# A change to a kernel

A Trainium2 kernel in Tile. Each change is traced through the code before it is run; then its result is given, and at the end why.

## The inputs

From the reference program:

~~~python
D_MODEL = 1024
BATCH = 1
SEQ = 512
DEPTH = 2
GRID_W = 64
CTX_LEN = 256
HEAD_DIM = 64
N_Q_HEADS = 8
N_KV_HEADS = 2
ATTN_WIDTH = N_Q_HEADS * HEAD_DIM
KV_WIDTH = 2 * N_KV_HEADS * HEAD_DIM
CONV_CH = D_MODEL - ATTN_WIDTH
CONF_K = 31
ROPE_AXIS_DIM = HEAD_DIM // 2
ROPE_THETA = 10000.0
Q_BLOCK = 128
EVEN_IN = ATTN_WIDTH + KV_WIDTH + 2 * CONV_CH
SC_K = 3
N_EXPERTS = 16
EC_CAPACITY = 2
EXPERT_FF = 1024
N_MOD = 6
EPS = 1e-6
N_EVEN = (DEPTH + 1) // 2
N_ODD = DEPTH // 2
kernel_name = "hybrid_attn_conformer_shortconv_ec_moe_dit"
_drawn_inputs = setup_inputs
def setup_inputs(seed: int = 0) -> dict:
    key = jax.random.key(seed)
    ks = iter(jax.random.split(key, 32))
    def nrm(shape, s):
        return jax.random.normal(next(ks), shape, jnp.float32) * s
    def gain(shape):
        return 1.0 + nrm(shape, 0.1)
    L, D, E, F = DEPTH, D_MODEL, N_EXPERTS, EXPERT_FF
    return {
        "x": nrm((BATCH, SEQ, D), 1.0),
        "c": nrm((BATCH, D), 1.0),
        "ctx": nrm((BATCH, CTX_LEN, D), 1.0),
        "c_ctx": nrm((D,), 1.0),
        "ada_w": nrm((L, D, N_MOD * D), 0.5 * D ** -0.5),
        "ada_b": nrm((L, N_MOD * D), 0.1),
        "norm1_g": gain((L, D)),
        "norm2_g": gain((L, D)),
        "ev_w_in": nrm((N_EVEN, D, EVEN_IN), D ** -0.5),
        "ev_q_g": gain((N_EVEN, HEAD_DIM)),
        "ev_k_g": gain((N_EVEN, HEAD_DIM)),
        "ev_conv_w": nrm((N_EVEN, CONF_K, CONV_CH), CONF_K ** -0.5),
        "ev_conv_b": nrm((N_EVEN, CONV_CH), 0.02),
        "ev_ln_g": gain((N_EVEN, CONV_CH)),
        "ev_ln_b": nrm((N_EVEN, CONV_CH), 0.02),
        "ev_w_out": nrm((N_EVEN, ATTN_WIDTH + CONV_CH, D), (ATTN_WIDTH + CONV_CH) ** -0.5),
        "sc_w_in": nrm((N_ODD, D, 3 * D), D ** -0.5),
        "sc_conv_w": nrm((N_ODD, SC_K, D), SC_K ** -0.5),
        "sc_w_out": nrm((N_ODD, D, D), D ** -0.5),
        "moe_w_r": nrm((L, D, E), D ** -0.5),
        "moe_w_gate": nrm((L, E, D, F), D ** -0.5),
        "moe_w_up": nrm((L, E, D, F), D ** -0.5),
        "moe_w_down": nrm((L, E, F, D), F ** -0.5),
        "final_g": gain((D,)),
    }
def setup_inputs(seed=0):
    import zlib
    import numpy as np
    out = dict(_drawn_inputs(seed))
    spreads = {}
    factors = {'ctx': 5.438,
     'ev_q_g': 8.0,
     'ev_k_g': 8.0,
     'ev_conv_b': 8.0,
     'ev_ln_g': 2.944,
     'ev_ln_b': 8.0}
    for name, (base, spread) in spreads.items():
        noise = np.random.default_rng([zlib.crc32(name.encode()), seed]).standard_normal(out[name].shape)
        drawn = base * np.exp(spread * noise) if base else spread * noise
        out[name] = jnp.asarray(drawn.astype(out[name].dtype))
    for name, factor in factors.items():
        out[name] = (out[name] * factor).astype(out[name].dtype)
    return out
~~~

## The kernel

This version passes the check below.

~~~python
from contextlib import ExitStack
import concourse.bass as bass
import concourse.tile as tile
from concourse import mybir
from concourse.masks import make_identity
from concourse._compat import with_exitstack
F32 = mybir.dt.float32
F32R = mybir.dt.float32r
I32 = mybir.dt.int32
U32 = mybir.dt.uint32
AF = mybir.ActivationFunctionType
OP = mybir.AluOpType
AX = mybir.AxisListType
D = 1024
S = 512
KD = D // 128
NT = S // 128
NCTX = 2
NE = 16
EPS = 1e-6
TAPS = 31
PADW = 544
@with_exitstack
def backbone(ctx, tc, x, c, cx, c_ctx, ada_w, ada_b, norm1_g, norm2_g, ev_w_in, ev_q_g, ev_k_g,
             ev_conv_w, ev_conv_b, ev_ln_g, ev_ln_b, ev_w_out, sc_w_in, sc_conv_w, sc_w_out,
             moe_w_r, moe_w_gate, moe_w_up, moe_w_down, final_g, rope_cos, rope_sin, out):
    nc = tc.nc
    pe, act, dve, pool = nc.tensor, nc.scalar, nc.vector, nc.gpsimd
    ctx.enter_context(tc.manual_schedule())
    keep = ctx.enter_context(tc.tile_pool(name="keep", bufs=1))
    ringp = ctx.enter_context(tc.tile_pool(name="ringp", bufs=4))
    bigp = ctx.enter_context(tc.tile_pool(name="bigp", bufs=9))
    wp = ctx.enter_context(tc.tile_pool(name="wp", bufs=3))
    tp = ctx.enter_context(tc.tile_pool(name="tp", bufs=11))
    pp = ctx.enter_context(tc.tile_pool(name="pp", bufs=5))
    sp = ctx.enter_context(tc.tile_pool(name="sp", bufs=4))
    psum = ctx.enter_context(tc.tile_pool(name="psum", bufs=1, space=bass.MemoryType.PSUM))
    cnt = [0]
    def nm(p):
        cnt[0] += 1
        return f"{p}{cnt[0]}"
    def T(shape, dt=F32):
        return tp.tile(shape, dt, tag="t", name=nm("t"))
    def BIG(shape, dt=F32):
        return bigp.tile(shape, dt, tag="big", name=nm("big"))
    def W(shape, dt=F32):
        return wp.tile(shape, dt, tag="w", name=nm("w"))
    def P3(shape, dt=F32):
        return pp.tile(shape, dt, tag="p", name=nm("p"))
    def C4(shape, dt=F32):
        return tp.tile(shape, dt, tag="t", name=nm("t"))
    def RING(shape):
        return ringp.tile(shape, F32, tag="ring", name=nm("ring"))
    slots = [0]
    def SLOT(shape):
        slots[0] += 1
        i = (slots[0] - 1) % 14
        return RING(shape) if i < 4 else W(shape) if i < 7 else BIG(shape)
    def PA(shape):
        return psum.tile(shape, F32, tag="pa", name=nm("pa"), bufs=2)
    def PB(shape):
        return psum.tile(shape, F32, tag="pb", name=nm("pb"), bufs=4)
    def SM(shape, dt=F32, tag="sm", bufs=24):
        return sp.tile(shape, dt, tag=tag, name=nm("sm"), bufs=bufs)
    def K(shape, name, dt=F32):
        return keep.tile(shape, dt, tag=name, name=name)
    def bcast_rows(src, n):
        return bass.AP(tensor=src.tensor, offset=src.offset, ap=[[0, 128], [1, n]])
    hall = K([128, NT, D], "hall")
    h = [hall[:, t] for t in range(NT)]
    for t in range(NT):
        nc.sync.dma_start(h[t], x[0, t * 128:(t + 1) * 128, :])
    va = T([128, 128])
    act.dma_start(va[0:96], ada_b.rearrange("l (j p) -> (l j) p", p=128))
    act.dma_start(va[96:112], norm1_g.rearrange("l (j p) -> (l j) p", p=128))
    act.dma_start(va[112:128], norm2_g.rearrange("l (j p) -> (l j) p", p=128))
    vb = T([128, 128])
    act.dma_start(vb[36:44], c.rearrange("l (j p) -> (l j) p", p=128))
    act.dma_start(vb[44:52], c_ctx.rearrange("(j p) -> j p", p=128))
    act.dma_start(vb[0:4], ev_conv_b.rearrange("l (j p) -> (l j) p", p=128))
    act.dma_start(vb[4:8], ev_ln_g.rearrange("l (j p) -> (l j) p", p=128))
    act.dma_start(vb[8:12], ev_ln_b.rearrange("l (j p) -> (l j) p", p=128))
    act.dma_start(vb[12:36], sc_conv_w.rearrange("l k (j p) -> (l k j) p", p=128))
    vc = T([128, 128])
    act.dma_start(vc[0:124], ev_conv_w.rearrange("l k (j p) -> (l k j) p", p=128))
    qkg = K([128, 128], "qkg")
    pool.dma_start(qkg[:, 0:64], bcast_rows(ev_q_g, 64))
    pool.dma_start(qkg[:, 64:128], bcast_rows(ev_k_g, 64))
    cst = K([128, 2, NT, 32], "cst")
    pool.dma_start(cst[:, 0], rope_cos.rearrange("(t p) f -> p t f", p=128))
    pool.dma_start(cst[:, 1], rope_sin.rearrange("(t p) f -> p t f", p=128))
    wr = K([128, 2, KD, NE], "wr")
    for l in range(2):
        pool.dma_start(wr[:, l], moe_w_r[l].rearrange("(k p) e -> p k e", p=128))
    wra = K([128, KD, 32], "wra")
    pool.memset(wra, 0.0)
    ident = K([128, 128], "ident")
    make_identity(nc, ident)
    ones = K([128, 128], "ones")
    dve.memset(ones, 1.0)
    G5 = K([128, D], "G5")
    iota = K([128, S], "iota")
    pool.iota(iota, pattern=[[1, S]], base=0, channel_multiplier=0, allow_small_or_imprecise_dtypes=True)
    def vec_T(src, n, name):
        p = PB([128, 128])
        pe.transpose(p[:, 0:n], src[0:n, :], ident[0:n, 0:n])
        dst = K([128, n], name)
        dve.tensor_copy(dst, p[:, 0:n])
        return dst
    vbT = vec_T(vb, 52, "vbT")
    vaT = vec_T(va, 128, "vaT")
    vcT = vec_T(vc, 124, "vcT")
    csil = K([128, KD, 32], "csil")
    dve.memset(csil, 0.0)
    act.activation(csil[:, :, 0], vbT[:, 36:44], AF.Silu)
    act.activation(csil[:, :, 1], vbT[:, 44:52], AF.Silu)
    mT = [[K([128, 48], f"mT{l}{b}") for b in range(2)] for l in range(2)]
    def ada_finish(l, r, ps):
        st = T([128, 4, 128])
        act.copy(st, ps.rearrange("p (a b) -> p a b", b=128))
        pt = PB([128, 4, 4, 32])
        for cb in range(4):
            pe.transpose(pt[:, cb], st[:, cb, :], ident)
        for b in range(2 if l == 0 and r == 0 else 1):
            dve.tensor_tensor(
                mT[l][b][:, r * 16:(r + 1) * 16].rearrange("p (g a) -> p a g", a=4),
                pt[:, :, :, b],
                vaT[:, l * 48 + r * 16:l * 48 + (r + 1) * 16].rearrange("p (g a) -> p a g", a=4),
                op=OP.add)
    def ada_chunk(l, r, k):
        w = RING([128, 2048])
        nc.sync.dma_start(w, ada_w[l, k * 128:(k + 1) * 128, r * 2048:(r + 1) * 2048])
        return w
    def ada_vec_steps(l, rounds):
        for r in rounds:
            acc = [C4([128, 512]) for _ in range(4)]
            for k in range(KD):
                w = ada_chunk(l, r, k)
                for g in range(4):
                    wg = w[:, g * 512:(g + 1) * 512]
                    if k == 0:
                        dve.tensor_scalar(acc[g], wg, csil[:, k, 0:1], None, op0=OP.mult)
                    else:
                        dve.scalar_tensor_tensor(acc[g], wg, csil[:, k, 0:1], acc[g], op0=OP.mult, op1=OP.add)
                yield
            yield
            ps = PB([128, 512])
            for g in range(4):
                pe.matmul(ps[32 * g:32 * g + 32, :], ones[:, 0:32], acc[g], start=True, stop=True,
                          tile_position=(0, 32 * g))
            ada_finish(l, r, ps)
    def ada_steps(jobs, ahead):
        ws = {}
        ps = None
        for i, (l, r, k) in enumerate(jobs):
            for n in range(i, min(i + ahead + 1, len(jobs))):
                if n not in ws:
                    ws[n] = ada_chunk(*jobs[n])
            w = ws.pop(i)
            if k == 0:
                ps = PB([128, 512])
            for g in range(4):
                pe.matmul(ps[32 * g:32 * g + 32, :], csil[:, k, :], w[:, g * 512:(g + 1) * 512],
                          start=(k == 0), stop=(k == KD - 1), tile_position=(0, 32 * g))
            if k == KD - 1:
                ada_finish(l, r, ps)
            yield
    def mod_scale(l, b, g0, s0, name):
        a = K([128, KD], name)
        dve.scalar_tensor_tensor(a, mT[l][b][:, s0 * 8:s0 * 8 + 8], 1.0, vaT[:, g0:g0 + 8],
                                 op0=OP.add, op1=OP.mult)
        return a
    def row_bcast(col, dst):
        for half in range(2):
            p = PB([128, 4, 128])
            for j in range(4):
                dg = T([128, 128])
                dve.tensor_scalar(dg, ident, col[:, half * 4 + j:half * 4 + j + 1], None, op0=OP.mult)
                pe.matmul(p[:, j], ones, dg, start=True, stop=True)
            act.copy(dst[half], p.rearrange("p a b -> p (a b)"))
    def gate_rows(l):
        G2 = [C4([128, 512]) for _ in range(2)]
        row_bcast(mT[l][0][:, 16:24], G2)
        return G2
    def router_setup(l):
        a2 = mod_scale(l, 0, 112 + l * 8, 4, f"a2_{l}")
        sh2 = mT[l][0][:, 24:32]
        for k in range(KD):
            pool.tensor_scalar(wra[:, k, 0:NE], wr[:, l, k], a2[:, k:k + 1], None, op0=OP.mult)
        pc = PB([128, NE])
        for k in range(KD):
            pe.matmul(pc, sh2[:, k:k + 1].to_broadcast([128, 128]), wr[:, l, k], start=(k == 0), stop=(k == KD - 1))
        cb = SM([128, NE])
        dve.tensor_copy(cb, pc)
        return a2, sh2, cb
    def newton(v, ss, inv, n):
        dve.tensor_scalar(v, ss, inv, EPS, op0=OP.mult, op1=OP.add)
        ii = SM([128, n], I32, tag=f"nt{n}", bufs=4)
        dve.tensor_scalar(ii, v.bitcast(I32), 1, None, op0=OP.logical_shift_right)
        y = SM([128, n], tag=f"nt{n}", bufs=4)
        dve.tensor_scalar(y.bitcast(I32), ii, -1.0, float(0x5F3759DF), op0=OP.mult, op1=OP.add)
        dve.tensor_scalar(v, v, -0.5, None, op0=OP.mult)
        t = SM([128, n], tag=f"nt{n}", bufs=4)
        for _ in range(3):
            dve.tensor_tensor(t, y, y, op=OP.mult)
            dve.tensor_tensor(t, t, v, op=OP.mult)
            dve.scalar_tensor_tensor(y, t, 1.5, y, op0=OP.add, op1=OP.mult)
        return y
    def rms_rstd(tiles):
        n = len(tiles)
        ss = SM([128, n])
        for i, a in enumerate(tiles):
            junk = PA([128, D])
            act.activation(junk, a, AF.Square, accum_out=ss[:, i:i + 1])
        v = SM([128, n], tag=f"nt{n}", bufs=4)
        return newton(v, ss, 1.0 / D, n)
    def normalise(tiles, dst):
        rstd = rms_rstd(tiles)
        for i, a in enumerate(tiles):
            dve.tensor_scalar(dst[i], a, rstd[:, i:i + 1], None, op0=OP.mult)
    def split(hi, lo, src):
        act.copy(hi, src)
        pool.tensor_tensor(lo, src, hi.bitcast(F32), op=OP.subtract)
    def norm_T(xr, n, a, sh, hi, lo, hook=None, ks=range(KD), lag=2):
        w = n * 128
        for k in ks:
            p = PB([128, w])
            for t in range(n):
                pe.transpose(p[:, t * 128:(t + 1) * 128], xr[t][:, k * 128:(k + 1) * 128], ident)
            f = T([128, w])
            act.activation(f, p, AF.Identity, scale=a[:, k:k + 1], bias=sh[:, k:k + 1])
            dve.tensor_copy(hi(k), f)
            (pool if k % 2 else dve).tensor_tensor(lo(k), f, hi(k).bitcast(F32), op=OP.subtract)
            if hook and k >= lag:
                hook(k - lag)
        if hook:
            for k in range(KD - lag, KD):
                hook(k)
    def mm3(o, terms, first=True, last=True):
        n = len(terms)
        for i, (ah, al, bh, bl) in enumerate(terms):
            pe.matmul(o, ah, bh, start=first and i == 0, stop=False)
            pe.matmul(o, ah, bl, start=False, stop=False)
            pe.matmul(o, al, bh, start=False, stop=last and i == n - 1)
    def load_piece(src, c0, slot=None):
        w = (slot or RING)([128, KD, 256])
        nc.sync.dma_start(w, src[:, c0:c0 + 256].rearrange("(k p) n -> p k n", p=128))
        return w
    def split_cols(w, j):
        hl = W([128, 2, KD, 128], F32R)
        split(hl[:, 0], hl[:, 1], w[:, :, j * 128:(j + 1) * 128])
        return hl[:, 0], hl[:, 1]
    def split_rows(w, kh):
        hl = W([128, 2, 4, 256], F32R)
        split(hl[:, 0], hl[:, 1], w[:, kh * 4:(kh + 1) * 4, :])
        return hl[:, 0], hl[:, 1]
    def run_units(units, ahead=2, done=None):
        done = done or {}
        for i in range(min(ahead, len(units))):
            if i not in done:
                done[i] = units[i][0]()
        for i, (_, run) in enumerate(units):
            if i + ahead < len(units):
                done[i + ahead] = units[i + ahead][0]()
            run(done.pop(i))
    def chan_mm(p, w, Hh, Hl, mid=None):
        for kh in range(2):
            mm3(p, [(w[0][:, k], w[1][:, k], Hh[k], Hl[k]) for k in range(kh * 4, kh * 4 + 4)],
                first=(kh == 0), last=(kh == 1))
            if kh == 0 and mid:
                mid()
    def tok_mm(p, w, kh, Zh, Zl, n, mid=None):
        for t in range(n):
            ts_ = slice(t * 128, (t + 1) * 128)
            mm3(p[:, t], [(Zh[kh * 4 + k][:, ts_], Zl[kh * 4 + k][:, ts_], w[0][:, k], w[1][:, k])
                          for k in range(4)], first=(kh == 0 and t % 2 == 0), last=(kh == 1 and t % 2 == 1))
    xr = [BIG([128, 2, D]) for _ in range(2)]
    xr1 = [xr[t // 2][:, t % 2] for t in range(NT)]
    normalise(h, xr1)
    for _ in ada_steps([(0, 0, k) for k in range(KD)], 0):
        pass
    adas = ada_steps([(0, r, k) for r in (1, 2) for k in range(KD)] + [(1, 0, k) for k in range(KD)], 2)
    def fill(n):
        for _ in range(n):
            next(adas, None)
    a1 = mod_scale(0, 0, 96, 1, "a1_0")
    ac = mod_scale(0, 1, 96, 1, "ac_0")
    win = ev_w_in[0]
    pu0 = load_piece(win, 768, BIG)
    pg0 = load_piece(win, 1280, BIG)
    hc = BIG([128, 2, D])
    nc.sync.dma_start(hc, cx[0].rearrange("(t p) d -> p t d", p=128))
    hch = [hc[:, t] for t in range(NCTX)]
    hnh = [BIG([128, 4, S], F32R) for _ in range(2)]
    hnl = [BIG([128, 4, S], F32R) for _ in range(2)]
    Hh = [hnh[k // 4][:, k % 4] for k in range(KD)]
    Hl = [hnl[k // 4][:, k % 4] for k in range(KD)]
    raws = {"u0": pu0, "g0": pg0}
    first = {}
    def first_mm(p, w):
        def f(k):
            mm3(p, [(w[0][:, k], w[1][:, k], Hh[k], Hl[k])], first=(k == 0), last=(k == KD - 1))
        return f
    first[0] = split_cols(raws["u0"], 0)
    first_p = PB([128, S])
    norm_T(xr1, NT, a1, mT[0][0][:, 0:8], lambda k: Hh[k], lambda k: Hl[k], first_mm(first_p, first[0]))
    gpads = [None] * 4
    accs = [None] * 4
    def conv_steps():
        for j in range(4):
            while gpads[j] is None:
                yield
            pair = [C4([128, S]), C4([128, S])]
            gp = gpads[j]
            accs[j] = pair[0]
            dve.tensor_scalar(pair[0], gp[:, 0:S], vcT[:, j:j + 1], vbT[:, j:j + 1], op0=OP.mult, op1=OP.add)
            dve.tensor_scalar(pair[1], gp[:, 1:1 + S], vcT[:, 4 + j:5 + j], None, op0=OP.mult)
            yield
            for k in range(2, TAPS):
                acc = pair[k % 2]
                dve.scalar_tensor_tensor(acc, gp[:, k:k + S], vcT[:, k * 4 + j:k * 4 + j + 1], acc,
                                         op0=OP.mult, op1=OP.add)
                yield
            dve.tensor_tensor(pair[0], pair[0], pair[1], op=OP.add)
            yield
    conv = conv_steps()
    def taps(n):
        for _ in range(n):
            next(conv, None)
    qt = BIG([128, NT, 512])
    kvt = BIG([128, NT + NCTX, 256])
    ck = {}
    def need(name, c0):
        def f():
            raws[name] = load_piece(win, c0)
        return f
    def glu_units(j):
        def run_u(w):
            if j == 0:
                ck["u"] = first_p
                return
            ck["u"] = PB([128, S])
            chan_mm(ck["u"], w, Hh, Hl)
        def run_g(w):
            psg = PB([128, S])
            chan_mm(psg, w, Hh, Hl)
            sg = T([128, S])
            act.activation(sg, psg, AF.Sigmoid)
            gp = gpads[j] = C4([128, PADW])
            pool.memset(gp[:, 0:15], 0.0)
            pool.memset(gp[:, 15 + S:PADW], 0.0)
            dve.tensor_tensor(gp[:, 15:15 + S], ck["u"], sg, op=OP.mult)
        return [(lambda: split_cols(raws[f"u{j // 2}"], j % 2), run_u),
                (lambda: split_cols(raws[f"g{j // 2}"], j % 2), run_g)]
    def ctx_prep():
        xc = BIG([128, 2, D])
        xc1 = [xc[:, t] for t in range(NCTX)]
        normalise(hch, xc1)
        ck["h"] = BIG([128, KD, 256], F32R)
        ck["l"] = BIG([128, KD, 256], F32R)
        def flip_ctx(k):
            norm_T(xc1, NCTX, ac, mT[0][1][:, 0:8], lambda k: ck["h"][:, k], lambda k: ck["l"][:, k], ks=[k])
        return [lambda k=k: flip_ctx(k) for k in range(KD)]
    def kv_unit(kh):
        def run(w):
            if kh == 0:
                ck["p"] = PA([128, NT, 256])
                ck["c"] = PA([128, NCTX, 256])
            tok_mm(ck["p"], w, kh, Hh, Hl, NT)
            tok_mm(ck["c"], w, kh, [ck["h"][:, k] for k in range(KD)], [ck["l"][:, k] for k in range(KD)], NCTX)
            if kh == 1:
                act.copy(kvt[:, 0:NT], ck["p"])
                act.copy(kvt[:, NT:NT + NCTX], ck["c"])
        return (lambda: split_rows(raws["kv"], kh), run)
    def q_unit(i, kh):
        def run(w):
            if kh == 0:
                ck["p"] = PA([128, NT, 256])
            tok_mm(ck["p"], w, kh, Hh, Hl, NT)
            if kh == 1:
                act.copy(qt[:, :, i * 256:(i + 1) * 256], ck["p"])
        return (lambda: split_rows(raws[f"q{i}"], kh), run)
    rs = {}
    def head_rstd(tag, srcs, nhead):
        n = len(srcs) * nhead
        ss = SM([128, n], tag=f"ss{tag}", bufs=1)
        for t, a in enumerate(srcs):
            sq = T([128, nhead, 64])
            act.activation(sq, a.rearrange("p (a b) -> p a b", b=64), AF.Square)
            dve.tensor_reduce(ss[:, t * nhead:(t + 1) * nhead], sq, axis=AX.X, op=OP.add)
        vv = SM([128, n], tag=f"nt{tag}", bufs=1)
        rs[tag] = SM([128, n], tag=f"rs{tag}", bufs=1)
        dve.tensor_copy(rs[tag], newton(vv, ss, 1.0 / 64, n))
    def k_stats():
        head_rstd("k", [kvt[:, t, 0:128] for t in range(NT + NCTX)], 2)
    def q_stats(half):
        head_rstd(f"q{half}", [qt[:, t, half * 256:(half + 1) * 256] for t in range(NT)], 4)
    tabs = []
    def rope_tables():
        for i in range(2):
            tb = G5[:, i * 512:(i + 1) * 512].rearrange("p (a b c) -> p a b c", a=4, b=NT)
            g1 = qkg[:, i * 64:i * 64 + 32]
            g2 = qkg[:, i * 64 + 32:i * 64 + 64]
            for n_, (cs, g) in enumerate(((0, g1), (1, g2), (0, g2), (1, g1))):
                pool.tensor_tensor(tb[:, n_], cst[:, cs], g[:, None, :].to_broadcast([128, NT, 32]), op=OP.mult)
            tabs.append(tb)
    def rope(x1, x2, tb, u, d1, d2):
        pool.tensor_tensor(u[0], x1, tb[0], op=OP.mult)
        pool.tensor_tensor(u[1], x2, tb[1], op=OP.mult)
        pool.tensor_tensor(u[2], x2, tb[2], op=OP.mult)
        pool.tensor_tensor(u[3], x1, tb[3], op=OP.mult)
        pool.tensor_tensor(d1, u[0], u[1], op=OP.subtract)
        pool.tensor_tensor(d2, u[2], u[3], op=OP.add)
    KA = BIG([128, 2, (NT + NCTX) * 128], F32R)
    KB = BIG([128, 2, (NT + NCTX) * 128], F32R)
    dve.tensor_copy(KB[64:96], ones[64:96, 0:1][:, :, None].to_broadcast([32, 2, (NT + NCTX) * 128]))
    QT = [BIG([128, 4, S], F32R) for _ in range(2)]
    NK = NT + NCTX
    def k_prep():
        kn = P3([128, NK, 2, 64])
        dve.tensor_tensor(kn, kvt[:, :, 0:128].rearrange("p t (a b) -> p t a b", b=64),
                          rs["k"].rearrange("p (t a) -> p t a", a=2)[:, :, :, None].to_broadcast([128, NK, 2, 64]),
                          op=OP.mult)
        kr = P3([128, NK, 2, 64])
        dve.tensor_tensor(kr[:, NT:].rearrange("p t a b -> p (t a) b"), kn[:, NT:].rearrange("p t a b -> p (t a) b"),
                          qkg[:, 64:128][:, None, :].to_broadcast([128, 2 * NCTX, 64]), op=OP.mult)
        for a in range(2):
            u = T([128, 4, NT, 32])
            rope(kn[:, 0:NT, a, 0:32], kn[:, 0:NT, a, 32:64], [tabs[1][:, i] for i in range(4)],
                 [u[:, i] for i in range(4)], kr[:, 0:NT, a, 0:32], kr[:, 0:NT, a, 32:64])
        def halves_k(t):
            k2 = T([128, 2, 2, 2, 64], F32R)
            src = kr[:, t][:, :, None, :].to_broadcast([128, 2, 2, 64])
            dve.tensor_copy(k2[:, :, 0], src)
            dve.tensor_tensor(k2[:, :, 1], src, k2[:, :, 0].bitcast(F32), op=OP.subtract)
            return lambda: flip_k(t, k2)
        def flip_k(t, k2):
            p = PB([128, 2, 2, 128])
            for kv in range(2):
                for i in range(2):
                    pe.transpose(p[:, kv, i], k2[:, kv, i].bitcast(F32).rearrange("p a b -> p (a b)"), ident)
            act.copy(KA[:, :, t * 128:(t + 1) * 128], p[:, :, 0])
            act.copy(KB[0:64, :, t * 128:(t + 1) * 128], p[0:64, :, 1])
        return [lambda t=t: halves_k(t) for t in range(NK)]
    def q_prep(t, half):
        hs = slice(half * 4, half * 4 + 4)
        qq = P3([128, 2, 4, 64])
        qn, qr = qq[:, 0], qq[:, 1]
        dve.tensor_tensor(qn, qt[:, t].rearrange("p (a b) -> p a b", b=64)[:, hs],
                          rs[f"q{half}"][:, t * 4:t * 4 + 4][:, :, None].to_broadcast([128, 4, 64]), op=OP.mult)
        u = T([128, 4, 4, 32])
        rope(qn[:, :, 0:32], qn[:, :, 32:64], [tabs[0][:, i, t][:, None, :].to_broadcast([128, 4, 32]) for i in range(4)],
             [u[:, i] for i in range(4)], qr[:, :, 0:32], qr[:, :, 32:64])
        def halves_q():
            q2 = T([128, 4, 2, 64], F32R)
            dve.tensor_copy(q2[:, :, 0], qr)
            dve.tensor_tensor(q2[:, :, 1], qr, q2[:, :, 0].bitcast(F32), op=OP.subtract)
            return lambda: flip_q(q2)
        def flip_q(q2):
            p = PB([128, 4, 128])
            for i in range(4):
                pe.transpose(p[:, i], q2[:, i].bitcast(F32).rearrange("p a b -> p (a b)"), ident)
            act.copy(QT[half][:, :, t * 128:(t + 1) * 128], p)
        return halves_q
    units = (glu_units(0) + glu_units(1) + [kv_unit(0), kv_unit(1), q_unit(0, 0), q_unit(0, 1)] + glu_units(2)
             + [q_unit(1, 0), q_unit(1, 1)] + glu_units(3))
    later = []
    def advance(limit=None):
        todo = later[:limit]
        del later[:len(todo)]
        new = []
        for f in todo:
            g = f()
            if g:
                new += g if isinstance(g, list) else [g]
        later.extend(new)
    hooks = {0: [need("kv", 512), ctx_prep], 1: [need("q0", 0), rope_tables], 3: [need("u1", 1024)],
             4: [need("g1", 1536)], 5: [k_stats, k_prep], 6: [need("q1", 256)],
             7: [lambda: q_stats(0), lambda: q_prep(0, 0), lambda: q_prep(1, 0)],
             8: [lambda: q_prep(2, 0), lambda: q_prep(3, 0)],
             10: [lambda: score(0, 0, 0)],
             11: [lambda: score(0, 0, 1), lambda: score(0, 0, 2), lambda: q_stats(1)],
             12: [lambda: score(0, 0, 3), lambda: score(0, 1, 0), lambda: score(0, 1, 1),
                  lambda: q_prep(0, 1), lambda: q_prep(1, 1)],
             13: [lambda: score(0, 1, 2), lambda: score(0, 1, 3), lambda: max_rows(0)]}
    TU = [9] * 9 + [6, 5, 3, 2, 2]
    def wrap(i, u):
        def run(w):
            fill(1)
            u[1](w)
            advance(4)
            for f in hooks.get(i, []):
                g = f()
                if g:
                    later.extend(g if isinstance(g, list) else [g])
            taps(TU[i])
        return (u[0], run)
    def ln_steps():
        pm = PB([128, S])
        for j in range(4):
            pe.matmul(pm, ones, accs[j], start=(j == 0), stop=(j == 3))
        yield
        pv = None
        for j in range(4):
            dve.scalar_tensor_tensor(accs[j], pm, -1.0 / S, accs[j], op0=OP.mult, op1=OP.add)
            if j % 2:
                yield
        pv = PB([128, NT])
        for j in range(4):
            sq = T([128, S])
            act.activation(sq, accs[j], AF.Square)
            for t in range(NT):
                pe.matmul(pv[:, t:t + 1], sq[:, t * 128:(t + 1) * 128], ones[:, 0:1], start=(j == 0 and t == 0),
                          stop=(j == 3 and t == 3))
            yield
        rstd = newton(SM([128, NT], tag="nt4", bufs=4), pv, 1.0 / S, NT)
        yield
        yy = PB([128, S])
        for t in range(NT):
            dg = T([128, 128])
            dve.tensor_scalar(dg, ident, rstd[:, t:t + 1], None, op0=OP.mult)
            pe.matmul(yy[:, t * 128:(t + 1) * 128], ones, dg, start=True, stop=True)
        yield
        for j in range(4):
            dve.tensor_tensor(accs[j], accs[j], yy, op=OP.mult)
            yield
        yield "tail"
        for j in range(4):
            act.activation(accs[j], accs[j], AF.Silu, scale=vbT[:, 4 + j:5 + j], bias=vbT[:, 8 + j:9 + j])
            act.copy(gh[:, j], accs[j])
            dve.tensor_tensor(gl[:, j], accs[j], gh[:, j].bitcast(F32), op=OP.subtract)
    ln = ln_steps()
    NP = 4
    mm = [K([128, NT, 32], f"mm{i}") for i in range(2)]
    for m_ in mm:
        pool.memset(m_, 0.0)
    msk = K([128, 2], "msk")
    pool.memset(msk, 0.0)
    pool.memset(msk[64:68, 1:2], 1.0)
    pool.memset(msk[64:66, 1:2], 0.0)
    pool.memset(msk[64:66, 0:1], 1.0)
    mx, sb, qb, pts, pos, acc = {}, {}, {}, {}, {}, {}
    def score(pr, n_, t):
        hh = 2 * pr + n_
        g = hh // 4
        ts_ = slice(t * 128, (t + 1) * 128)
        if n_ == 0 and t == 0:
            mx[pr] = SM([128, 2, 2, NT], bufs=2, tag="mx")
            if pr == 0:
                dve.memset(mx[pr], -3.0e38)
        def mm2(o, ks_):
            pe.matmul(o, QT[g][:, hh % 4, ts_], KA[:, g, ks_], start=True, stop=False)
            pe.matmul(o, QT[g][0:64, hh % 4, ts_], KB[0:64, g, ks_], start=False, stop=True)
        if pr == 0:
            s_ = PA([128, 2, S])
            sf = s_.rearrange("p a b -> p (a b)")[:, 0:NK * 128]
            mm2(sf[:, 0:S], slice(0, S))
            mm2(sf[:, S:NK * 128], slice(S, NK * 128))
            dve.tensor_reduce(mx[pr][:, n_, 0, t:t + 1], sf, axis=AX.X, op=OP.max)
            return
        sa = PB([128, S])
        mm2(sa, slice(0, S))
        dve.tensor_reduce(mx[pr][:, n_, 0, t:t + 1], sa, axis=AX.X, op=OP.max)
        if t % 2 == 0:
            sb[hh] = PB([128, 2, 256])
        mm2(sb[hh][:, t % 2], slice(S, NK * 128))
        if t % 2:
            dve.tensor_reduce(mx[pr][:, n_, 1, t - 1:t + 1], sb[hh], axis=AX.X, op=OP.max)
    def max_rows(pr):
        m_ = mm[pr % 2]
        v = mx[pr]
        dve.tensor_tensor(v[:, :, 0], v[:, :, 0], v[:, :, 1], op=OP.max)
        hi = m_[:, :, 0:4].rearrange("p t (n w) -> p n w t", w=2)
        dve.tensor_scalar(hi[:, :, 0].bitcast(F32R), v[:, :, 0], -1.0, None, op0=OP.mult)
        dve.scalar_tensor_tensor(hi[:, :, 1].bitcast(F32R), v[:, :, 0], -1.0, hi[:, :, 0], op0=OP.mult,
                                 op1=OP.subtract)
        p = PB([128, S])
        for t in range(NT):
            pe.matmul(p[64:96, t * 128:(t + 1) * 128], m_[:, t], ident, start=True, stop=True, tile_position=(0, 64))
        for n_ in range(2):
            hh = 2 * pr + n_
            qb[hh] = T([128, S], F32R)
            act.copy(qb[hh][0:64], QT[hh // 4][0:64, hh % 4].bitcast(F32))
            act.activation(qb[hh][64:96], p[64:96], AF.Copy, scale=msk[64:96, n_:n_ + 1])
    def score_T(pr, kt):
        g = pr // 2
        ks_ = slice(kt * 128, (kt + 1) * 128)
        p = PA([128, 2, S])
        for n_ in range(2):
            hh = 2 * pr + n_
            pe.matmul(p[:, n_], KA[:, g, ks_], QT[g][:, hh % 4], start=True, stop=False)
            pe.matmul(p[:, n_], KB[0:96, g, ks_], qb[hh][0:96], start=False, stop=True)
        pts[pr, kt] = P3([128, 2, S])
        act.activation(pts[pr, kt], p, AF.Exp, scale=0.125)
    def apply_v(pr, kt):
        g = pr // 2
        if kt == 0:
            pos[pr] = PB([128, S])
            acc[pr] = P3([128, 2, S])
        po = pos[pr]
        pt = pts[pr, kt]
        for n_ in range(2):
            pe.matmul(po[64 * n_:64 * n_ + 64], kvt[:, kt, 128 + g * 64:192 + g * 64], pt[:, n_],
                      start=(kt == 0), stop=(kt == NK - 1), tile_position=(0, 64 * n_))
        if kt:
            pool.tensor_tensor(acc[pr], pts[pr, 0] if kt == 1 else acc[pr], pt, op=OP.add)
        if kt == NK - 1:
            pos[pr] = T([128, S])
            act.copy(pos[pr], po)
    rws = {}
    def attn_sums(pr):
        sums = PB([128, NT, 2])
        for t in range(NT):
            for n_ in range(2):
                pe.matmul(sums[:, t, n_:n_ + 1], acc[pr][:, n_, t * 128:(t + 1) * 128], ones[:, 0:1], start=True,
                          stop=True)
        rinv = SM([128, NT, 2], tag="rinv", bufs=2)
        dve.reciprocal(rinv, sums)
        rws[pr] = T([128, NT, 2, 64])
        act.copy(rws[pr], rinv[:, :, :, None].to_broadcast([128, NT, 2, 64]))
    def attn_out(pr):
        rr = PB([128, S])
        for t in range(NT):
            pe.matmul(rr[:, t * 128:(t + 1) * 128], rws[pr][:, t].rearrange("p a b -> p (a b)"), ident, start=True,
                      stop=True)
        o = T([128, S])
        dve.tensor_tensor(o, pos[pr], rr, op=OP.mult)
        act.copy(mh[:, pr], o)
        dve.tensor_tensor(ml[:, pr], o, mh[:, pr].bitcast(F32), op=OP.subtract)
    run_units([wrap(i, u) for i, u in enumerate(units)], done=first)
    mh = BIG([128, 4, S], F32R)
    ml = BIG([128, 4, S], F32R)
    gh = BIG([128, 4, S], F32R)
    gl = BIG([128, 4, S], F32R)
    NM = NP * NK
    wout = {}
    plan = {}
    def at(m, f, *args):
        plan.setdefault(m, []).append((f, args))
    for pr in range(NP):
        if pr == 0:
            at(pr * NK + NK + 1, attn_sums, pr)
            at(pr * NK + NK + 2, attn_out, pr)
            continue
        for i, o_ in enumerate((-8, -7, -7, -6, -5, -5, -4, -3)):
            at(pr * NK + o_, score, pr, i // 4, i % 4)
        at(pr * NK - 2, max_rows, pr)
        at(pr * NK + NK + 1, attn_sums, pr)
        at(pr * NK + NK + 2, attn_out, pr)
    def woven(m):
        advance(2)
        if m < 11:
            taps(2)
            fill(1)
        if m == 11:
            taps(124)
        if m >= 11 and "tail" not in wout:
            if next(ln) == "tail":
                wout["tail"] = True
        if m == 15:
            wout["G2"] = gate_rows(0)
        if m == 16:
            wout["r"] = router_setup(0)
        if m == 18:
            wout[0] = load_piece(ev_w_out[0], 0)
            wout[1] = load_piece(ev_w_out[0], 256)
            wout["s"] = {n_: split_rows(wout[n_], 0) for n_ in range(2)}
    for m in range(-2, NM + 3):
        if -1 <= m < NM - 1:
            score_T((m + 1) // NK, (m + 1) % NK)
        for f, args in plan.get(m, ()):
            f(*args)
        if m in (0, 1):
            later.append(q_prep(m + 2, 1))
        if 0 <= m < NM:
            apply_v(m // NK, m % NK)
            woven(m)
    fill(48)
    for _ in ln:
        pass
    def out_proj(l, wout, zh, zl, ow, G2, before=(), done=None):
        ssp = SM([128, 4, NT], tag="ssp", bufs=1)
        pa = {}
        ps = {}
        def unit(i, kh):
            def prep():
                if i not in ow:
                    ow[i] = load_piece(wout, i * 256)
                return split_rows(ow[i], kh)
            def run(w):
                cs = slice(i * 256, (i + 1) * 256)
                if kh == 0:
                    pa[i] = PA([128, NT, 256])
                tok_mm(pa[i], w, kh, zh, zl, NT)
                for f, j in after.get((i, kh), ()):
                    f(j)
                if kh == 0:
                    return
                o = [T([128, 2, 256]) for _ in range(2)]
                for th in range(2):
                    dve.tensor_tensor(o[th], pa[i][:, 2 * th:2 * th + 2],
                                      G2()[i // 2][:, (i % 2) * 256:(i % 2) * 256 + 256][:, None, :].to_broadcast([128, 2, 256]), op=OP.mult)
                    dve.tensor_tensor(hall[:, 2 * th:2 * th + 2, cs], hall[:, 2 * th:2 * th + 2, cs], o[th],
                                      op=OP.add)
                    for t in (2 * th, 2 * th + 1):
                        act.activation(o[th][:, t % 2], h[t][:, cs], AF.Square, accum_out=ssp[:, i, t:t + 1])
            return prep, run
        hT = {}
        def logits_flip(i):
            for k in (2 * i, 2 * i + 1):
                p = PB([128, S])
                for t in range(NT):
                    pe.transpose(p[:, t * 128:(t + 1) * 128], h[t][:, k * 128:(k + 1) * 128], ident)
                hT[k] = T([128, S])
                (act.copy if k % 2 else dve.tensor_copy)(hT[k], p)
        def logits_mm(i):
            if i == 0:
                ps["l"] = PB([128, 128])
            pl = ps["l"]
            for k in (2 * i, 2 * i + 1):
                for t in range(NT):
                    pe.matmul(pl[32 * t:32 * t + 32, :], wra[:, k], hT[k][:, t * 128:(t + 1) * 128],
                              start=(k == 0), stop=(k == KD - 1), tile_position=(0, 32 * t))
        after = {(1, 1): [(logits_flip, 0)], (2, 0): [(logits_mm, 0), (logits_flip, 1)], (3, 0): [(logits_mm, 1)],
                 (3, 1): [(logits_flip, 2)]}
        run_units(list(before) + [unit(i, kh) for i0 in (0, 2) for kh in range(2) for i in (i0, i0 + 1)], done=done)
        logits_mm(2)
        logits_flip(3)
        logits_mm(3)
        return ssp, ps["l"]
    zh = [mh[:, k] for k in range(4)] + [gh[:, k] for k in range(4)]
    zl = [ml[:, k] for k in range(4)] + [gl[:, k] for k in range(4)]
    route0 = out_proj(0, ev_w_out[0], zh, zl, {0: wout[0], 1: wout[1]}, lambda: wout["G2"],
                      done=wout["s"])
    def moe(l, setup, route):
        a2, sh2, cb = setup
        ssp, pl = route
        lg = T([128, 128])
        act.copy(lg, pl)
        pt = PB([128, NT, 32])
        pe.transpose(pt.rearrange("p a b -> p (a b)"), lg, ident)
        ss = SM([128, NT])
        dve.tensor_reduce(ss, ssp.rearrange("p a b -> p b a"), axis=AX.X, op=OP.add)
        rstd = newton(SM([128, NT], tag="nt4", bufs=4), ss, 1.0 / D, NT)
        lt = SM([128, NT, NE], tag="af", bufs=2)
        dve.tensor_tensor(lt, pt[:, :, 0:NE], rstd[:, :, None].to_broadcast([128, NT, NE]), op=OP.mult)
        dve.tensor_tensor(lt, lt, cb[:, None, :].to_broadcast([128, NT, NE]), op=OP.add)
        mx = SM([128, NT])
        dve.tensor_reduce(mx, lt, axis=AX.X, op=OP.max)
        af = SM([128, NT, NE], tag="af", bufs=2)
        dve.tensor_tensor(af, lt, mx[:, :, None].to_broadcast([128, NT, NE]), op=OP.subtract)
        act.activation(af, af, AF.Exp)
        sm = SM([128, NT])
        dve.tensor_reduce(sm, af, axis=AX.X, op=OP.add)
        rc = SM([128, NT])
        dve.reciprocal(rc, sm)
        dve.tensor_tensor(af, af, rc[:, :, None].to_broadcast([128, NT, NE]), op=OP.mult)
        pq = PB([128, S])
        for t in range(NT):
            pe.transpose(pq[0:NE, t * 128:(t + 1) * 128], af[:, t], ident)
        work = [T([128, S]) for _ in range(2)]
        dve.tensor_copy(work[0][0:NE], pq[0:NE])
        xr = [BIG([128, 2, D]) for _ in range(2)]
        xr2 = [xr[t // 2][:, t % 2] for t in range(NT)]
        for t in range(NT):
            act.activation(xr2[t], h[t], AF.Copy, scale=rstd[:, t:t + 1])
        gd = SM([128, 128], tag="gd", bufs=2)
        ix = SM([128, 64], U32, tag="ix", bufs=1)
        idd = SM([128, 128], tag="gd", bufs=2)
        for r in range(8):
            g8 = gd[0:NE, r * 8:(r + 1) * 8]
            src, dst = work[r % 2][0:NE], work[1 - r % 2][0:NE]
            dve.max(out=g8, in_=src)
            if r < 7:
                dve.match_replace(out=dst, in_to_replace=g8, in_values=src, imm_value=-1.0)
            dve.max_index(out=ix[0:NE, r * 8:(r + 1) * 8], in_max=g8, in_values=src)
        dve.tensor_copy(gd[0:NE, 64:128], gd[0:NE, 0:64])
        dve.tensor_copy(idd[0:NE, 0:64], ix[0:NE])
        dve.tensor_copy(idd[0:NE, 64:128], ix[0:NE])
        pg = PB([128, 2, NE])
        pe.transpose(pg[:, 0], gd[0:NE], ident[0:NE, 0:NE])
        pe.transpose(pg[:, 1], idd[0:NE], ident[0:NE, 0:NE])
        gateT = SM([128, NE], tag="gateT", bufs=1)
        dve.tensor_copy(gateT, pg[:, 0])
        isel = SM([128, NE // 2], tag="isel", bufs=1)
        pgi = pg[:, 1].rearrange("p (a b) -> p a b", b=2)
        dve.tensor_copy(isel[0:64], pgi[0:64, :, 0])
        dve.tensor_copy(isel[64:128], pgi[64:128, :, 1])
        def gather(pair):
            C = P3([128, S])
            dve.tensor_scalar(C, iota, isel[:, pair:pair + 1], None, op0=OP.is_equal)
            pp_ = PB([128, NT, 128])
            for t in range(NT):
                pe.transpose(pp_[:, t], C[:, t * 128:(t + 1) * 128], ident)
            Pm = T([128, NT, 128])
            act.copy(Pm, pp_)
            pa = PA([128, KD, 128])
            xs = [C4([128, 4, 128]) for _ in range(2)]
            def part(ks):
                for k in ks:
                    for t in range(NT):
                        pe.matmul(pa[:, k], xr2[t][:, k * 128:(k + 1) * 128], Pm[:, t],
                                  start=(t == 0), stop=(t == NT - 1))
                for k in ks:
                    dve.tensor_scalar(xs[k // 4][:, k % 4], pa[:, k], a2[:, k:k + 1], sh2[:, k:k + 1],
                                      op0=OP.mult, op1=OP.add)
            return C, xs, part
        def scatter(C, ys):
            for t in range(NT):
                for dh in range(2):
                    ds = slice(dh * 512, (dh + 1) * 512)
                    p = PB([128, 512])
                    pe.matmul(p, C[:, t * 128:(t + 1) * 128], ys[dh], start=True, stop=True)
                    dve.tensor_tensor(h[t][:, ds], h[t][:, ds], p, op=OP.add)
        def chunks(src, e):
            for kk in range(0, KD, 2):
                w = SLOT([128, 2, D])
                nc.sync.dma_start(w, src[l, e, kk * 128:(kk + 2) * 128, :].rearrange("(k p) n -> p k n", p=128))
                for k in (kk, kk + 1):
                    yield k, w[:, k - kk]
        def halves(ps, lhs, w, k):
            for f in range(2):
                pe.matmul(ps[64 * f:64 * f + 64, :], lhs, w[:, f * 512:(f + 1) * 512], start=(k == 0),
                          stop=(k == KD - 1), tile_position=(0, 64 * f))
        cur = gather(0)
        cur[2](range(0, 2))
        cur[2](range(2, 4))
        prev = None
        for pair in range(NE // 2):
            C, xs, part = cur
            ys = [T([128, 512]) for _ in range(2)]
            for par in range(2):
                e = pair * 2 + par
                ps_ = slice(par * 64, par * 64 + 64)
                pgu = []
                for src in (moe_w_gate, moe_w_up):
                    ps = PB([128, 512])
                    for k, w in chunks(src, e):
                        if e == 0 and src is moe_w_gate and k in (2, 4):
                            part(range(k + 2, k + 4))
                        halves(ps, xs[k // 4][:, k % 4, ps_], w, k)
                    pgu.append(ps)
                sl = T([128, 512])
                act.activation(sl, pgu[0], AF.Silu)
                hid = T([128, 4, 128])
                dve.tensor_tensor(hid, sl.rearrange("p (a b) -> p a b", b=128),
                                  pgu[1].rearrange("p (a b) -> p a b", b=128), op=OP.mult)
                if e == 0:
                    row_bcast(mT[l][0][:, 40:48], [G5[:, 0:512], G5[:, 512:1024]])
                if par == 0 and prev is not None:
                    scatter(*prev)
                if par == 1 and pair + 1 < NE // 2:
                    cur = gather(pair + 1)
                    cur[2](range(KD))
                ph = PB([128, 4, 128])
                for j in range(4):
                    pe.transpose(ph[:, j], hid[:, j], ident)
                hT = P3([128, 4, 128])
                act.copy(hT, ph)
                po = PB([128, 512])
                for k, w in chunks(moe_w_down, e):
                    halves(po, hT[:, k % 4, (k // 4) * 64:(k // 4) * 64 + 64], w, k)
                for dh in range(2):
                    hs = slice(64 * dh, 64 * dh + 64)
                    ds = slice(dh * 512, (dh + 1) * 512)
                    dve.scalar_tensor_tensor(ys[dh][ps_], po[hs], gateT[hs, e:e + 1],
                                             G5[hs, ds], op0=OP.mult, op1=OP.mult)
            prev = (C, ys)
        scatter(*prev)
    moe(0, wout["r"], route0)
    praw = {}
    for i in range(3):
        praw[i] = load_piece(sc_w_in[0], (D, 2 * D, 0)[i], BIG)
    a1 = mod_scale(1, 0, 104, 1, "a1_1")
    xr = [BIG([128, 2, D]) for _ in range(2)]
    xr1 = [xr[t // 2][:, t % 2] for t in range(NT)]
    first = {0: split_cols(praw[0], 0)}
    normalise(h, xr1)
    hnh = [BIG([128, 4, S], F32R) for _ in range(2)]
    hnl = [BIG([128, 4, S], F32R) for _ in range(2)]
    Hh = [hnh[k // 4][:, k % 4] for k in range(KD)]
    Hl = [hnl[k // 4][:, k % 4] for k in range(KD)]
    first_p = PB([128, S])
    norm_T(xr1, NT, a1, mT[1][0][:, 0:8], lambda k: Hh[k], lambda k: Hl[k], first_mm(first_p, first[0]))
    zhb = [None] * 2
    zlb = [None] * 2
    ada1 = ada_vec_steps(1, range(1, 3))
    cur = {}
    class Z:
        def __init__(self, buf):
            self.buf = buf
        def __getitem__(self, k):
            return self.buf[k // 4][:, k % 4]
    zh, zl = Z(zhb), Z(zlb)
    def sc_unit(j, i):
        def prep():
            if j % 2 == 0 and j:
                praw[i] = load_piece(sc_w_in[0], (D, 2 * D, 0)[i] + (j // 2) * 256)
            return split_cols(praw[i], j % 2)
        def run(w):
            if j or i:
                p = PB([128, S])
                chan_mm(p, w, Hh, Hl)
            else:
                p = first_p
            next(ada1, None)
            if i == 0:
                cur["c"] = T([128, S])
                act.copy(cur["c"], p)
            elif i == 1:
                gp = C4([128, PADW])
                pool.memset(gp[:, 0:1], 0.0)
                pool.memset(gp[:, 1 + S:2 + S], 0.0)
                dve.tensor_tensor(gp[:, 1:1 + S], cur["c"], p, op=OP.mult)
                y = cur["y"] = T([128, S])
                dve.tensor_scalar(y, gp[:, 0:S], vbT[:, 12 + j:13 + j], None, op0=OP.mult)
                for k in (1, 2):
                    dve.scalar_tensor_tensor(y, gp[:, k:k + S], vbT[:, 12 + k * 8 + j:13 + k * 8 + j], y,
                                             op0=OP.mult, op1=OP.add)
            else:
                if j % 4 == 0:
                    zhb[j // 4] = BIG([128, 4, S], F32R)
                    zlb[j // 4] = BIG([128, 4, S], F32R)
                y = cur["y"]
                dve.tensor_tensor(y, y, p, op=OP.mult)
                act.copy(zh[j], y)
                dve.tensor_tensor(zl[j], y, zh[j].bitcast(F32), op=OP.subtract)
            if (j, i) == (6, 2):
                for _ in ada1:
                    pass
                cur["G2"] = gate_rows(1)
                cur["r"] = router_setup(1)
        return prep, run
    route1 = out_proj(1, sc_w_out[0], zh, zl, {}, lambda: cur["G2"],
                      before=[sc_unit(j, i) for j in range(KD) for i in range(3)], done=first)
    moe(1, cur["r"], route1)
    fg = BIG([128, D])
    pool.dma_start(fg, bcast_rows(final_g, D))
    rstd = rms_rstd(h)
    for t in range(NT):
        o = BIG([128, D])
        dve.scalar_tensor_tensor(o, h[t], rstd[:, t:t + 1], fg, op0=OP.mult, op1=OP.mult)
        nc.sync.dma_start(out[0, t * 128:(t + 1) * 128, :], o)
_INS = ['x', 'c', 'ctx', 'c_ctx', 'ada_w', 'ada_b', 'norm1_g', 'norm2_g', 'ev_w_in', 'ev_q_g', 'ev_k_g',
        'ev_conv_w', 'ev_conv_b', 'ev_ln_g', 'ev_ln_b', 'ev_w_out', 'sc_w_in', 'sc_conv_w', 'sc_w_out',
        'moe_w_r', 'moe_w_gate', 'moe_w_up', 'moe_w_down', 'final_g', 'rope_cos', 'rope_sin']
_OUTS = [((1, 512, 1024), 'float32')]
def _rope_tables():
    import numpy as _np
    f = _np.float32
    pos = _np.arange(S)
    row, col = (pos // 64).astype(f), (pos % 64).astype(f)
    inv = _np.power(f(10000.0), -_np.arange(0, 32, 2).astype(f) / f(32)).astype(f)
    ang = _np.concatenate([row[:, None] * inv, col[:, None] * inv], axis=-1).astype(f)
    return _np.cos(ang).astype(f), _np.sin(ang).astype(f)
def kernel(**inputs):
    import numpy as _np
    import concourse.bacc as _bacc
    import concourse.tile as _tile
    from concourse import mybir as _mybir
    from concourse.bass_utils import run_bass_kernel_spmd as _run
    inputs = dict(inputs)
    inputs['rope_cos'], inputs['rope_sin'] = _rope_tables()
    nc = _bacc.Bacc("TRN2", target_bir_lowering=False, num_devices=1)
    arrays, args = {}, []
    for name in _INS:
        a = _np.ascontiguousarray(inputs[name])
        arrays[f"in_{name}_dram"] = a
        args.append(nc.dram_tensor(f"in_{name}_dram", a.shape, _mybir.dt.from_np(a.dtype), kind="ExternalInput").ap())
    for i, (shape, dtype) in enumerate(_OUTS):
        dt = _mybir.dt.from_np(_np.dtype(dtype))
        args.append(nc.dram_tensor(f"out_{i}_dram", shape, dt, kind="ExternalOutput").ap())
    with _tile.TileContext(nc) as tc:
        backbone(tc, *args)
    r = _run(nc, [arrays], core_ids=[0])
    got = tuple(r.results[0][f"out_{i}_dram"] for i in range(len(_OUTS)))
    return got[0]
~~~

## The check

Each version is built for the chip and then run in the instruction-level simulator with its race detector on. The run must end, and the outputs must be finite and agree with the reference within bounds. A version can fail by a data race, a semaphore race, a deadlock, NaN or inf, wrong values, a read of memory that it has not written, or a refusal by the build. The simulator fills memory that was never written with NaN and refuses most reads of bytes that still belong to an earlier tile. Tile gives a tile its slot at its first write; tiles of one tag take their slots in the order in which the code first writes them, while other ready work may be reordered; a deadlock over slots is found when the kernel is built. The race detector takes semaphore waits and drains, with what follows from them, as order. Queue order serves between TensorE's matmuls and transposes, except in the row-tile case below; on another engine it does not order a compute instruction's write after an earlier compute instruction's read, whatever the distance. It also counts as data races, when nothing orders them, two engines on one PSUM bank and 32-partition quadrant, reads included; two matmuls from different row tiles of one tiling mode into one bank and quadrant; and two Pool instructions in which different Q7 cores both read or both write the same 16 partitions, the cores being counted from each operand's start partition. A wait on an engine's compute instruction covers its earlier compute instructions. Most reads of SBUF or PSUM bytes last written under another tensor's name are refused, padding included.

## Change 1, to the kernel above

~~~diff
--- before.py
+++ after.py
@@ -483,7 +483,7 @@
              12: [lambda: score(0, 0, 3), lambda: score(0, 1, 0), lambda: score(0, 1, 1),
                   lambda: q_prep(0, 1), lambda: q_prep(1, 1)],
              13: [lambda: score(0, 1, 2), lambda: score(0, 1, 3), lambda: max_rows(0)]}
-    TU = [9] * 9 + [6, 5, 3, 2, 2]
+    TU = [9] * 9 + [8, 7, 5, 4, 3]
     def wrap(i, u):
         def run(w):
             fill(1)
@@ -649,12 +649,13 @@
         at(pr * NK + NK + 2, attn_out, pr)
     def woven(m):
         advance(2)
-        if m < 11:
+        if m < 12:
             taps(2)
+        if 1 <= m < 9:
             fill(1)
-        if m == 11:
+        if m == 12:
             taps(124)
-        if m >= 11 and "tail" not in wout:
+        if m >= 12 and "tail" not in wout:
             if next(ln) == "tail":
                 wout["tail"] = True
         if m == 15:
~~~

### Trace

1. The diff, in order.
   - `TU` tail goes from 6,5,3,2,2 to 8,7,5,4,3: more conv taps after units 9 to 13 (tag "t" tiles, DVE).
   - `taps(2)` runs for m = 0..11 instead of 0..10.
   - `fill(1)` runs for m = 1..8 instead of 0..10 (ada tile of tag "pb", ring loads, `mT`).
   - `taps(124)` and the first `next(ln)` move from m = 11 to m = 12 (ln tiles `pm`, `pv`, `yy`, tag "pb").

2. Taps. Each channel group yields 1 + 29 + 1 = 31 times, so a full conv is 124 steps. The old `TU` sums to 99, the new one to 108. Is a group run before its `gpads[j]` exists? `while gpads[j] is None: yield` turns such a call into an empty step, and `taps(124)` at m = 12 finishes anything left before `next(ln)` reads `accs`. Values are intact.

3. Ada jobs. `adas` holds 16 jobs for (0,1) and (0,2), then 8 for (1,0): 24. The 14 wrapped units run one each. Before the change, m = 0..10 supplied 11 more, so job 24 ran at m = 9. Now m = 1..8 supplies 8: 22 in all. Job 16 runs at m = 2, job 17 at m = 3, job 22 at m = 8. Jobs 23 and 24 remain for `fill(48)` after the loop.

4. Does `gate_rows(0)` at m = 15 or `router_setup(0)` at m = 16 read unwritten `mT[0][0]`? Columns 16:48 are written when jobs 8 and 16 finish, by m = 2. `mT[1][0]` columns 0:16 are first read after the first moe, past `fill(48)`. Both reads are covered.

5. What stays open meanwhile? Job 17 has `k == 0`, so `ps = PB([128, 512])` is first written at m = 3. Its last read is `act.copy(st, ps...)` in `ada_finish`, reached at job 24. That tile, call it A, is now live from m = 3 until after m = 26. Tag "pb" has `bufs=4`.

6. Count of live "pb" tiles in code order.
   - m = 2: the (0,2) tile, `pos[0]`, `sb` from score(1,1,2), and `pt` of `ada_finish` make 4. It fits.
   - m = 5: A, `pos[0]`, `sb`, then `sa` for score(2,0,1) make 4. It fits.
   - m = 9: A, `pos[1]`, `sb`, `sa` make 4. It fits.
   - m = 11: score(3,0,1) likewise makes 4; score(3,0,2) leaves a new `sb`, and `pos[1]` is copied out at kt = 5.
   - m = 12: score(3,0,3) closes `sb`; `pos[2]` opens; `next(ln)` writes `pm` and yields. Live: A, `pos[2]`, `pm`.

7. m = 13. The plan holds attn_sums(1), score(3,1,0), score(3,1,1), and runs before `woven(13)`. `sums` makes 4 and is freed by the reciprocal. score(3,1,0): `sa` makes 4 and is freed by its reduce, then `sb` takes that place. score(3,1,1) then writes `sa = PB([128, S])` with A, `pos[2]`, `pm` and `sb` all open: a fifth tile for four slots.

8. Can any of the four be released first?
   - `sb` is released by the reduce after `mm2(sb[hh][:, t % 2], ...)`, behind the `sa` matmuls in code.
   - `pm` is read by `accs` updates in woven(13) and woven(14).
   - `pos[2]` is copied at m = 17, after more `apply_v` matmuls.
   - A needs jobs 23 and 24, after the loop.
   Each release lies later in the code than the `sa` write. With `tc.manual_schedule()` holding the written order, TensorE stands at `sa` and the releases behind it cannot come.

9. Is this count consistent with the passing version? There A ends at m = 9 and `pm` opens at m = 11, so the same point holds `pos[2]`, `pm`, `sb`, `sa`: exactly 4. The count agrees with `bufs=4`, and the fifth is A.

10. Later places. At m = 20 `yy` opens, and it stays open past the loop because its fourth multiply now falls there. Together with A, `sums` or `rr` this makes 3 at m = 25 and 26, and `pt` makes 3 in `fill(48)`. These add no excess.

11. Weighing. No value or unwritten-read fault appears, and the tag "t" shift from more taps was not summed. The shortage at m = 13 follows from the code order and would be found while slots are assigned in the build. Only a scheduler free to hoist one of these releases, such as the DVE reads of `pm`, would escape it, and the printed lines ask for a manual schedule. The forecast is a slot deadlock.

Verdict before the run: it deadlocks (chance of passing: 6 in 100).

### Result

The version deadlocked.

~~~text
DeadlockException: Deadlock detected!
Tile ring426_2541 (needed by I-2542, InstDMACopy from kernel.py::247) is waiting for a slot of tag 'ring' of pool 'ringp' (bufs=4); all of that tag's slots are held by ring308_1913, ring315_1947, ring387_2275, ring388_2277.
Tile pb346_2095 (needed by I-2096, InstMatmult from kernel.py::552) is waiting for a slot of tag 'pb' of pool 'psum' (bufs=4); all of that tag's slots are held by pb277_1769, pb336_2048, pb338_2063, pb345_2092.
If the tiles on a line above must be live at the same time, raise bufs= for their tag or give some of them another tag.
  line 974, in kernel: with _tile.TileContext(nc) as tc:
~~~

## Trying a fix

Steps 5 to 8 found it: pb346_2095 is the fifth tile, `sa`; the holders, in order, are A (pb277_1769), `pos[2]`, `pm` and `sb`. The ring line likely follows from the same unfinished jobs. The `fill(1)` window must supply two more jobs before `pm` opens.

~~~diff
--- before.py
+++ after.py
@@ -652,5 +652,5 @@
         if m < 12:
             taps(2)
-        if 1 <= m < 9:
+        if 1 <= m < 11:
             fill(1)
         if m == 12:
~~~

Ten fills at m = 1 to 10 complete all 24 jobs, so A closes two rounds before `pm` opens, and m = 13 holds four tiles. The new tight point is m = 10: A, `pos[1]`, `sb` from score(3,0,0) and `pt` make exactly four. Tag "t" then holds about nine of eleven with `st`, and reaches eleven at m = 20. The later `yy` adds no excess, so a hidden second shortage looks unlikely. Chance of passing: 88 in 100.

The patched version passed the check.

The run confirms the build and the checked values; it confirms no single count, and the version was not run on a chip. The patch cures the fault, giving back the change's emptied rounds m = 9 and 10. "`pt` make exactly four" is false: A is read out first, so three. "reaches eleven at m = 20": ten, `rws` being read before `o`. "before `pm` opens": before `sa` at m = 13 suffices.

## Why change 1 failed

A tile keeps its slot until its last access, and a later tile of the tag must wait for a free one. That a later tile of the tag must wait for a free slot comes from the message. Before the change, `fill(1)` at m = 0 to 10 ended the ada jobs at m = 9, two rounds before `pm` opened, so the two lives never met.

On a chip. The build stops while the instructions are being ordered, so no program exists and nothing reaches a chip.

The trace in hindsight. Steps 5, 7 and 8 decided it, and step 9's count of four for the passing version holds.

Step 6 is false where it says "and `pt` of `ada_finish` make 4". `act.copy(st, ps...)` is the last read of the ada tile and precedes the first write of `pt`, so the count when `pt` opens is 3. The fourth tile at m = 2 is instead the `p` of `flip_q`, which `advance(2)` runs just before, with the ada tile, `pos[0]` and `sb` open. Step 10 is false for the same reason in "`pt` makes 3 in `fill(48)`": the true count is 2, `yy` and `pt`. Neither changes the result.

The tag "t" total that step 11 left unsummed was not settled by the failure. The patched version keeps the same taps and the same start of `ln` and passed, so the shifted taps caused no shortage of tag "t" there.

To carry over. When a change delays the last access of a tile, as a later last step of an interleaved generator does, follow that tile from first write to last access and recount every live tile of that tag at each later allocation, using the exact order within one trip. A point where the passing count is already at `bufs` has no room for one more life that reaches it.
